# A second buffer for each expert's first up-projection chunk, carved from merged SBUF scratch, with the tensor loop unrolled by expert pairs and two waits moved

A Trainium2 kernel in raw Bass, reviewed for correctness before it was run.

## The reference

~~~python
import jax, jax.numpy as jnp
from jax import lax
import numpy as np
D_MODEL = 1024
BATCH = 1
SEQ = 256
DEPTH = 1
HEAD_DIM = 64
DIL_GROUPS = ((128, 1), (512, 4), (2048, 16))
DIL_HEADS_PER_GROUP = 4
DIL_HEADS = DIL_HEADS_PER_GROUP * len(DIL_GROUPS)
DIL_OUT = DIL_HEADS_PER_GROUP * HEAD_DIM
SB_HEADS = 8
SB_OUT = SB_HEADS * HEAD_DIM
ROPE_THETA = 500000.0
ROPE_DIMS = HEAD_DIM // 4
Q_BLOCK = 128
N_EXPERTS = 32
TOP_K = 4
D_EXPERT = D_MODEL
SWIGLU_ALPHA = 1.702
SWIGLU_LIMIT = 7.0
MOE_BLOCK = 256
NORM_EPS = 1e-6
NEG_INF = -1e30
IN_COLS = 3 * DIL_HEADS * HEAD_DIM + 3 * SB_HEADS * HEAD_DIM + 2 * D_MODEL
kernel_name = "hybrid_dilated_stickbreaking_moe_layer"
def rms_norm(x, gain):
    xf = x.astype(jnp.float32)
    y = xf * lax.rsqrt(jnp.mean(xf * xf, axis=-1, keepdims=True) + NORM_EPS)
    return (y * gain.astype(jnp.float32)).astype(x.dtype)
def partial_rope(t, positions):
    half = ROPE_DIMS // 2
    inv_freq = ROPE_THETA ** (-(jnp.arange(half, dtype=jnp.float32) * 2.0 / ROPE_DIMS))
    ang = positions.astype(jnp.float32)[..., None] * inv_freq
    cos = jnp.cos(ang)[:, :, None, :]
    sin = jnp.sin(ang)[:, :, None, :]
    tr = t[..., :ROPE_DIMS].astype(jnp.float32)
    t1, t2 = tr[..., :half], tr[..., half:]
    rot = jnp.concatenate([t1 * cos - t2 * sin, t2 * cos + t1 * sin], axis=-1)
    return jnp.concatenate([rot.astype(t.dtype), t[..., ROPE_DIMS:]], axis=-1)
def dilated_group_attention(q, k, v, window, dilation):
    b, s, h, hd = q.shape
    r = dilation
    n_back = window // dilation
    length = s // r
    nb = -(-length // Q_BLOCK)
    lp = nb * Q_BLOCK
    def to_sub(t):
        t = t.reshape(b, length, r, h, hd).transpose(0, 2, 1, 3, 4)
        t = jnp.pad(t, ((0, 0), (0, 0), (0, lp - length), (0, 0), (0, 0)))
        return t.reshape(b, r, nb, Q_BLOCK, h, hd).astype(jnp.float32)
    def with_prev(t):
        prev = jnp.pad(t, ((0, 0), (0, 0), (1, 0), (0, 0), (0, 0), (0, 0)))[:, :, :-1]
        return jnp.concatenate([prev, t], axis=3)
    qs = to_sub(q)
    kc = with_prev(to_sub(k))
    vc = with_prev(to_sub(v))
    scores = jnp.einsum('brnqhd,brnkhd->brnhqk', qs, kc) * (hd ** -0.5)
    blk = jnp.arange(nb)[:, None, None]
    qi = jnp.arange(Q_BLOCK)[None, :, None] + Q_BLOCK
    ki = jnp.arange(2 * Q_BLOCK)[None, None, :]
    dist = qi - ki
    valid = (dist >= 0) & (dist <= n_back) & (blk * Q_BLOCK + ki - Q_BLOCK >= 0)
    scores = jnp.where(valid[None, None, :, None], scores, NEG_INF)
    m = jnp.max(scores, axis=-1, keepdims=True)
    p = jnp.exp(scores - m)
    den = jnp.sum(p, axis=-1)
    out = jnp.einsum('brnhqk,brnkhd->brnqhd', p, vc) / jnp.swapaxes(den, -1, -2)[..., None]
    lse = jnp.swapaxes(m[..., 0] + jnp.log(den), -1, -2)
    def from_sub(t):
        t = t.reshape((b, r, lp) + t.shape[4:])[:, :, :length]
        return jnp.swapaxes(t, 1, 2).reshape((b, s) + t.shape[3:])
    return from_sub(out), from_sub(lse)
def dilated_mixture(q, k, v):
    outs, lses = [], []
    for g, (window, dilation) in enumerate(DIL_GROUPS):
        sl = slice(g * DIL_HEADS_PER_GROUP, (g + 1) * DIL_HEADS_PER_GROUP)
        o, l = dilated_group_attention(q[:, :, sl], k[:, :, sl], v[:, :, sl], window, dilation)
        outs.append(o)
        lses.append(l)
    outs = jnp.stack(outs)
    alpha = jax.nn.softmax(jnp.stack(lses), axis=0)
    return jnp.sum(alpha[..., None] * outs, axis=0)
def stick_breaking_attention(q, k, v):
    b, s, h, hd = q.shape
    nb = s // Q_BLOCK
    qb = jnp.moveaxis(q.reshape(b, nb, Q_BLOCK, h, hd), 1, 0).astype(jnp.float32)
    kf = k.astype(jnp.float32)
    vf = v.astype(jnp.float32)
    key_idx = jnp.arange(s)
    def one_block(args):
        q_blk, i = args
        z = jnp.einsum('bqhd,bkhd->bhqk', q_blk, kf) * (hd ** -0.5)
        t = i * Q_BLOCK + jnp.arange(Q_BLOCK)
        causal = key_idx[None, :] < t[:, None]
        log_beta = jax.nn.log_sigmoid(z)
        log_not = jnp.where(causal, -jax.nn.softplus(z), 0.0)
        suffix = lax.cumsum(log_not, axis=3, reverse=True) - log_not
        weights = jnp.where(causal, jnp.exp(log_beta + suffix), 0.0)
        return jnp.einsum('bhqk,bkhd->bqhd', weights, vf)
    out = lax.map(one_block, (qb, jnp.arange(nb)))
    return jnp.moveaxis(out, 0, 1).reshape(b, s, h, hd)
def hybrid_mixer(h, positions, w_in, w_branch_a, w_branch_b, w_out):
    b, s, _ = h.shape
    widths = [DIL_HEADS * HEAD_DIM] * 3 + [SB_HEADS * HEAD_DIM] * 3 + [D_MODEL, D_MODEL]
    cuts = [int(v) for v in np.cumsum(widths)[:-1]]
    proj = h @ w_in
    qa, ka, va, qb, kb, vb, ga, gb = jnp.split(proj, cuts, axis=-1)
    qa = partial_rope(qa.reshape(b, s, DIL_HEADS, HEAD_DIM), positions)
    ka = partial_rope(ka.reshape(b, s, DIL_HEADS, HEAD_DIM), positions)
    va = va.reshape(b, s, DIL_HEADS, HEAD_DIM)
    ya = dilated_mixture(qa, ka, va).reshape(b, s, DIL_OUT).astype(h.dtype) @ w_branch_a
    yb = stick_breaking_attention(qb.reshape(b, s, SB_HEADS, HEAD_DIM),
                                  kb.reshape(b, s, SB_HEADS, HEAD_DIM),
                                  vb.reshape(b, s, SB_HEADS, HEAD_DIM)).reshape(b, s, SB_OUT).astype(h.dtype) @ w_branch_b
    merged = jax.nn.sigmoid(ga) * ya + jax.nn.sigmoid(gb) * yb
    return merged @ w_out
def clamped_swiglu(hu):
    x_glu = jnp.minimum(hu[..., ::2], SWIGLU_LIMIT)
    x_lin = jnp.clip(hu[..., 1::2], -SWIGLU_LIMIT, SWIGLU_LIMIT)
    return x_glu * jax.nn.sigmoid(SWIGLU_ALPHA * x_glu) * (x_lin + 1.0)
def moe_ffn(h, w_router, b_router, w_up, b_up, w_down, b_down):
    b, s, d = h.shape
    n_tok = b * s
    xf = h.reshape(n_tok, d)
    logits = (xf @ w_router + b_router).astype(jnp.float32)
    top_val, top_idx = lax.top_k(logits, TOP_K)
    top_w = jax.nn.softmax(top_val, axis=-1)
    n_assign = n_tok * TOP_K
    flat_e = top_idx.reshape(-1)
    flat_tok = jnp.arange(n_assign, dtype=jnp.int32) // TOP_K
    order = jnp.argsort(flat_e, stable=True)
    e_sorted = flat_e[order]
    counts = jnp.bincount(flat_e, length=N_EXPERTS)
    padded = (counts + MOE_BLOCK - 1) // MOE_BLOCK * MOE_BLOCK
    pad_end = jnp.cumsum(padded)
    pad_start = pad_end - padded
    start = jnp.cumsum(counts) - counts
    dest = pad_start[e_sorted] + jnp.arange(n_assign) - start[e_sorted]
    n_blocks = -(-n_assign // MOE_BLOCK) + N_EXPERTS
    n_slots = n_blocks * MOE_BLOCK
    tok_buf = jnp.full((n_slots,), n_tok, jnp.int32).at[dest].set(flat_tok[order])
    gate_buf = jnp.zeros((n_slots,), jnp.float32).at[dest].set(top_w.reshape(-1)[order])
    block_expert = jnp.minimum(jnp.searchsorted(pad_end, jnp.arange(n_blocks) * MOE_BLOCK, side='right'),
                               N_EXPERTS - 1)
    x_pad = jnp.concatenate([xf, jnp.zeros((1, d), xf.dtype)], axis=0)
    def expert_chunk(args):
        toks, e = args
        hu = x_pad[toks] @ w_up[e] + b_up[e]
        return clamped_swiglu(hu) @ w_down[e] + b_down[e]
    ys = lax.map(expert_chunk, (tok_buf.reshape(n_blocks, MOE_BLOCK), block_expert))
    ys = ys.reshape(n_slots, d).astype(jnp.float32) * gate_buf[:, None]
    out = jnp.zeros((n_tok + 1, d), jnp.float32).at[tok_buf].add(ys)[:n_tok]
    return out.reshape(b, s, d).astype(h.dtype)
def setup_inputs(seed: int = 0) -> dict:
    key = jax.random.key(seed)
    ks = jax.random.split(key, 24)
    def normal(k, shape, scale):
        return jax.random.normal(k, shape, jnp.float32) * scale
    L, D, E, F = DEPTH, D_MODEL, N_EXPERTS, D_EXPERT
    positions = (jnp.arange(SEQ, dtype=jnp.int32)[None, :]
                 + jax.random.randint(ks[2], (BATCH, 1), 0, 4096, dtype=jnp.int32))
    return {
        "x": normal(ks[0], (BATCH, SEQ, D), 1.0),
        "c": normal(ks[1], (BATCH, D), 1.0),
        "positions": positions,
        "ada_w": normal(ks[3], (L, D, 6 * D), D ** -0.5),
        "ada_b": normal(ks[4], (L, 6 * D), 0.01),
        "norm_mix_pre": 1.0 + normal(ks[5], (L, D), 0.05),
        "norm_mix_post": 1.0 + normal(ks[6], (L, D), 0.05),
        "norm_ffn_pre": 1.0 + normal(ks[7], (L, D), 0.05),
        "norm_ffn_post": 1.0 + normal(ks[8], (L, D), 0.05),
        "w_in": normal(ks[9], (L, D, IN_COLS), D ** -0.5),
        "w_branch_a": normal(ks[10], (L, DIL_OUT, D), DIL_OUT ** -0.5),
        "w_branch_b": normal(ks[11], (L, SB_OUT, D), SB_OUT ** -0.5),
        "w_out": normal(ks[12], (L, D, D), D ** -0.5),
        "w_router": normal(ks[13], (L, D, E), D ** -0.5),
        "b_router": normal(ks[14], (L, E), 0.01),
        "w_up": normal(ks[15], (L, E, D, 2 * F), D ** -0.5),
        "b_up": normal(ks[16], (L, E, 2 * F), 0.01),
        "w_down": normal(ks[17], (L, E, F, D), F ** -0.5),
        "b_down": normal(ks[18], (L, E, D), 0.01),
    }
def reference(x, c, positions, ada_w, ada_b, norm_mix_pre, norm_mix_post, norm_ffn_pre, norm_ffn_post,
              w_in, w_branch_a, w_branch_b, w_out, w_router, b_router, w_up, b_up, w_down, b_down):
    for layer in range(DEPTH):
        mod = (jax.nn.silu(c) @ ada_w[layer] + ada_b[layer]).astype(x.dtype)
        shift1, scale1, gate1, shift2, scale2, gate2 = jnp.split(mod[:, None, :], 6, axis=-1)
        h = rms_norm(x, norm_mix_pre[layer]) * (1.0 + scale1) + shift1
        y = hybrid_mixer(h, positions, w_in[layer], w_branch_a[layer], w_branch_b[layer], w_out[layer])
        x = (x + gate1 * rms_norm(y, norm_mix_post[layer])).astype(x.dtype)
        h = rms_norm(x, norm_ffn_pre[layer]) * (1.0 + scale2) + shift2
        y = moe_ffn(h, w_router[layer], b_router[layer], w_up[layer], b_up[layer], w_down[layer], b_down[layer])
        x = (x + gate2 * rms_norm(y, norm_ffn_post[layer])).astype(x.dtype)
    return x
_drawn_inputs = setup_inputs
def setup_inputs(seed=0):
    import zlib
    import numpy as np
    out = dict(_drawn_inputs(seed))
    spreads = {}
    factors = {'b_up': 8.0, 'b_down': 8.0}
    for name, (base, spread) in spreads.items():
        noise = np.random.default_rng([zlib.crc32(name.encode()), seed]).standard_normal(out[name].shape)
        drawn = base * np.exp(spread * noise) if base else spread * noise
        out[name] = __import__('jax').numpy.asarray(drawn.astype(out[name].dtype))
    for name, factor in factors.items():
        out[name] = (out[name] * factor).astype(out[name].dtype)
    return out
~~~

## The kernel before

This version passed the check below.

Parts that the change does not touch are left out, as marked.

~~~python
from contextlib import ExitStack
import numpy as np
import concourse.bass as bass
from concourse import mybir
ALU = mybir.AluOpType
ACT = mybir.ActivationFunctionType
F32 = mybir.dt.float32
I32 = mybir.dt.int32
AX_X = mybir.AxisListType.X
ds = bass.ds
P = 128
D = 1024
KT = D // P
T = 256
TT = T // P
HD = 64
NG, SLOTS = 3, 4
DIL_W = NG * SLOTS * HD
SB_H = 8
SB_W = SB_H * HD
QA, KA, VA = 0, DIL_W, 2 * DIL_W
QB = 3 * DIL_W
KB, VB = QB + SB_W, QB + 2 * SB_W
GA = QB + 3 * SB_W
GB = GA + D
HALF = 8
E = 32
TOPK = 4
F = 1024
FT = F // P
LIMIT, ALPHA = 7.0, 1.702
EPS = 1e-6
SCALE = HD ** -0.5
NEG = -1e30
CW = 512
RING = 6
PASSES = [[(4, 0)], [(2, 0)], [(1, 0)], [(1, 0), (4, 128)], [(1, 0), (2, 128)], [(1, 0), (1, 128)]]
CLASS_FROM = [33, 65, 129, 161, 193]
SUB = 4
TRI = 384
C_ID = 0
C_EPS = C_ID + P
C_SEL = C_EPS + 1
C_FREQ = C_SEL + 1
C_FIRST = C_FREQ + HALF
C_ONE, C_LE, C_GE, C_ST, C_NG, C_IOTA = (C_FIRST + i * P for i in range(6))
C_MASK = C_IOTA + T
C_I32 = C_MASK + NG * P + NG * T
C_I64 = C_I32 + P
C_STACK = C_I64 + P
C_W = C_STACK + E
R_ADAB, R_G = 0, 48
R_C = R_G + 4 * KT
R_N = R_C + KT
def constants():
# ... lines 56 to 63 left out
    c[:, C_IOTA:C_IOTA + T] = np.arange(T)[None, :]
    at = C_MASK
    for tt in range(TT):
        for window, dil in ((128, 1), (512, 4), (2048, 16)):
            dist = (tt * P + i)[:, None] - np.arange((tt + 1) * P)[None, :]
            ok = (dist >= 0) & (dist <= window) & (dist % dil == 0)
            c[:, at:at + dist.shape[1]] = np.where(ok, 0.0, NEG)
            at += dist.shape[1]
    freq = (500000.0 ** (-(np.arange(HALF, dtype=np.float32) * 2.0 / (2 * HALF)))).astype(np.float32)
    c[:, C_FREQ:C_FREQ + HALF] = freq[None, :]
# ... lines 74 to 77 left out
    c[:, C_STACK:C_STACK + E] = i[:, None] % E == np.arange(E)[None, :]
    return c
def two_pi_parts():
    a = np.float32(6.28125)
    b = np.float32(np.round((2 * np.pi - float(a)) * 2.0 ** 20) / 2.0 ** 20)
    return float(a), float(b), float(np.float32(2 * np.pi - float(a) - float(b)))
class Units:
    def __init__(self, full, free):
        self.full, self.free, self.count, self.place = full, free, [0] * 8, {}
    def add(self, name, bank):
        self.place[name] = (bank, self.count[bank])
        self.count[bank] += 1
    def bank(self, name):
        return self.place[name][0]
    def wait_free(self, eng, name):
        b, n = self.place[name]
        if not isinstance(n, int) or n > 0:
            eng.wait_ge(self.free[b], n)
    def wait_full(self, eng, name):
        b, n = self.place[name]
        eng.wait_ge(self.full[b], n + 1)
    def wait_read(self, eng, name):
        b, n = self.place[name]
        eng.wait_ge(self.free[b], n + 1)
def layer_kernel(nc, a, out):
    ctx = ExitStack()
    with ctx:
        def sb(name, width, dt=F32, rows=P):
            return ctx.enter_context(nc.sbuf_tensor(name, [rows, width], dt))
        def sem(name):
            return ctx.enter_context(nc.semaphore(name))
        ring = sb("ring", RING * KT * CW)
        cst = sb("cst", C_W)
        x_res = sb("x_res", TT * D)
        xn = sb("xn", TT * D)
        hT = sb("hT", KT * T)
        arena = sb("arena", 14848)
        yaT = sb("yaT", 2 * T)
        ybT = sb("ybT", 4 * T)
        grow = sb("grow", D)
        b_down_sb = sb("b_down_sb", D, rows=E)
        bup = sb("bup", CW)
        silu_rep = sb("silu_rep", KT * 32)
        w_router_sb = sb("w_router_sb", KT * E)
        cols = sb("cols", R_N)
        mod = sb("mod", 48)
        small = sb("small", 96)
        rope = sb("rope", 6 * TT * HALF)
        pos_i = sb("pos_i", TT, I32)
        small_rows = sb("small_rows", P, rows=R_N)
        b_router_sb = sb("b_router_sb", E, rows=1)
        cls_i = sb("cls_i", E + 1, I32)
        ident = cst[:, C_ID:C_ID + P]
        ones = cst[:, C_ONE:C_ONE + P]
        tri_le = cst[:, C_LE:C_LE + P]
        tri_ge = cst[:, C_GE:C_GE + P]
        iota = cst[:, C_IOTA:C_IOTA + T]
        def slot(g):
            s = g % RING
            return ring[:, s * KT * CW:(s + 1) * KT * CW]
        def chunk(g, width=CW, kt=KT):
            return slot(g)[:, 0:kt * width].rearrange("p (k n) -> p k n", k=kt)
        x3 = x_res[:, :].rearrange("p (t d) -> p t d", t=TT)
        xn3 = xn[:, :].rearrange("p (t d) -> p t d", t=TT)
        hT3 = hT[:, :].rearrange("p (k t) -> p k t", k=KT)
        def region(at, shape):
            n = int(np.prod(shape))
            v = arena[:, at:at + n]
            if len(shape) == 2:
                v = v.rearrange("p (x y) -> p x y", x=shape[0])
            elif len(shape) == 3:
                v = v.rearrange("p (x y z) -> p x y z", x=shape[0], y=shape[1])
            return v
        qk = region(0, (TT, 2 * DIL_W))
        vtok = region(3072, (TT, DIL_W + SB_W))
        qkT = region(5632, (12, T))
        sbT = region(8704, (8, T))
        gates = region(10752, (16, T))
        sbw = region(10752, (10, TRI))
        prob = xn[:, 0:NG * P + NG * T]
        probT = region(8704, (NG, TRI))
        merged = region(0, (KT, T))
        brw = region(2048, (4, T))
        h2 = region(0, (TT, D))
        XT = region(2048, (KT, T))
        hid = region(4096, (2, 4 * CW // 2))
        hidT = region(6144, (2, D))
        Y = region(8192, (2, D))
        S = region(10240, (TT, T))
        Sg = region(10752, (2, TT * P))
        GT = region(11264, (2, T))
        GTg = {4: hT[:, 0:4 * T].rearrange("p (g t) -> p g t", g=4),
               2: hT[:, 4 * T:6 * T].rearrange("p (g t) -> p g t", g=2)}
        xw = region(11776, (8, T))
        pick = yaT[:, :].rearrange("p (c m) -> p c m", c=4)
        lg = region(13824, (8, TT * E))
        posm = region(14336, (TT, E + 1))
        gate = region(14336 + 2 * (E + 1), (TT, E + 1))
        top = region(14336 + 4 * (E + 1), (TT, 8))
        posm2 = region(14336 + 4 * (E + 1) + 16, (TT, E + 1))
        gT = region(14592, (T,))
        lpT = region(10240, (T,))
        row2 = region(4096, (D,))
        def junk(tt):
            return arena[:, 8192 + tt * D:8192 + (tt + 1) * D]
        diag1 = hT[:, 0:D]
        diag2 = region(2048, (D,))
        psum = ctx.enter_context(nc.psum_tensor("psum", [P, 8 * 512], F32))
        ps = [psum[:, b * 512:(b + 1) * 512] for b in range(8)]
        bank_full = [sem(f"bank_full{b}") for b in range(8)]
        bank_free = [sem(f"bank_free{b}") for b in range(8)]
        slot_full = [sem(f"slot_full{s}") for s in range(RING)]
        ld_cst, ld_rows, ld_x, ld_pos, ld_small = map(sem, (
            "ld_cst", "ld_rows", "ld_x", "ld_pos", "ld_small"))
        xn_ready, ec_ready, silu_ready, ang_ready, rope_ready = map(sem, (
            "xn_ready", "ec_ready", "silu_ready", "ang_ready", "rope_ready"))
        rot_done, pick_ready, sb_na, sb_e, sb_ln = map(sem, (
            "rot_done", "pick_ready", "sb_na", "sb_e", "sb_ln"))
        sb_sp, sb_l, sb_w, dl_max, dl_exp = map(sem, (
            "sb_sp", "sb_l", "sb_w", "dl_max", "dl_exp"))
        dl_p, sig_ready, merged_ready, diag_ready, x1_ready = map(sem, (
            "dl_p", "sig_ready", "merged_ready", "diag_ready", "x1_ready"))
        x1n_ready, sel_ready, lexp_ready, lmax_ready, gate_ready = map(sem, (
            "x1n_ready", "sel_ready", "lexp_ready", "lmax_ready", "gate_ready"))
        cls_ready, s_ready, g_ready, sg_ready = map(sem, (
            "cls_ready", "s_ready", "g_ready", "sg_ready"))
        m_ready, act_ready, acc_done, out_ready, stored = map(sem, (
            "m_ready", "act_ready", "acc_done", "out_ready", "stored"))
        rms_ready, sq_ready = map(sem, (
            "rms_ready", "sq_ready"))
        up_full, up_read, dn_full, dn_read, at_full, at_read, gt_full, gt_read, xg_full, xg_read = map(sem, (
            "up_full", "up_read", "dn_full", "dn_read", "at_full", "at_read", "gt_full", "gt_read",
            "xg_full", "xg_read"))
        part_full, part_read, gt_zero = sem("part_full"), sem("part_read"), sem("gt_zero")
        xe_full, xe_read = sem("xe_full"), sem("xe_read")
        chain = sem("chain")
        front = []
        where = {}
# ... lines 216 to 235 left out
        NF = len(front)
# ... lines 237 to 285 left out
        for b in range(4):
            un.add(f"acc{b}", b)
        released = {}
        for name, unit in [(f"ada{m}", f"ar{m}") for m in range(12)] + [("sbq", "sbq1"), ("sbk", "sbk1"),
                           ("sbv", "sbv1"), ("qk0", "qk01"), ("qk1", "qk11"), ("qk2", "qk21"), ("va0", "va01"),
                           ("va1", "va1"), ("gate0", "g1"), ("gate1", "g3"), ("gate2", "g5"), ("gate3", "g7"),
                           ("wa", "br7"), ("wb", "br7"), ("wo0", "y10"), ("wo1", "y11")]:
            b, n = un.place[unit]
            released[name] = (bank_full[b], n + 1)
        names = sorted(where, key=where.get)
        front_fills = [16 * len(range(b, NF, RING)) for b in range(RING)]
        def expert_slot(e, c):
            b = (NF + c) % RING
            return slot(NF + c), slot_full[b], front_fills[b] + (e + 1) * (16 if c < 4 else 64)
        def by_class(eng, cls, body):
            def split(a, b):
                if a == b:
                    return body(a)
                m = (a + b) // 2
                with eng.If(cls <= m):
                    split(a, m)
                with eng.Else():
                    split(m + 1, b)
            split(0, len(PASSES) - 1)
        XG_BANK = ((4, 6, 6, 7), (6, 7, 4, 5))
        XE_BANK = (7, 4, 5, 7)
        def at_bank(n_p, last, u):
            if n_p == 1:
                return (7, 5)[u]
            return (6 if last else 4) + u
        block = ctx.enter_context(nc.Block())
        @block.sync
        def _(sp):
            rows = small_rows
            for r, name, count in ((R_C, "c", KT), (R_ADAB, "ada_b", 48), (R_G, "norm_mix_pre", KT),
                                   (R_G + KT, "norm_mix_post", KT), (R_G + 2 * KT, "norm_ffn_pre", KT),
                                   (R_G + 3 * KT, "norm_ffn_post", KT)):
                sp.dma_start(rows[r:r + count, :], a[name][0].rearrange("(k p) -> k p", p=P)).then_inc(ld_rows, 16)
            sp.dma_start(cst[:, 0:C_FIRST], a["cst"][:, 0:C_FIRST]).then_inc(ld_cst, 16)
            sp.dma_start(x3, a["x"][0].rearrange("(t p) d -> p t d", p=P)).then_inc(ld_x, 16)
            for g, (src, kt, width) in enumerate(front):
                if g >= RING:
                    sp.wait_ge(*released[names[g - RING]])
                sp.dma_start(chunk(g, width, kt), src).then_inc(slot_full[g % RING], 16)
            def expert_chunks(e, first):
                for c in range(6):
                    if first:
                        sp.wait_ge(*released[names[NF + c - RING]])
                    elif c < 4:
                        sp.wait_ge(up_full, e * 4 - 3 + c)
                    else:
                        sp.wait_ge(dn_full, e * 2 - 1 + c - 4)
                    to, full, _ = expert_slot(e, c)
                    to = to.rearrange("p (k n) -> p k n", k=KT)
                    if c < 4:
                        src = a["w_up"][0][ds(e, 1), :, c * CW:(c + 1) * CW]
                        sp.dma_start(to, src.rearrange("e (k p) n -> p (e k) n", p=P)).then_inc(full, 16)
                        continue
                    src = a["w_down"][0][ds(e, 1), :, (c - 4) * CW:(c - 3) * CW]
                    src = src.rearrange("e (u h s f) n -> u h f (e s) n", u=2, h=2, s=SUB)
                    for u in range(2):
                        for h in range(2):
                            sp.dma_start(to[h * 64:(h + 1) * 64, u * SUB:(u + 1) * SUB, :],
                                         src[u, h]).then_inc(full, 16)
            expert_chunks(0, True)
            with sp.Fori(1, E) as e:
                expert_chunks(e, False)
            for tt in range(TT):
                sp.wait_ge(out_ready, 2 * (tt + 1))
                sp.dma_start(out[0, tt * P:(tt + 1) * P, :], xn3[:, tt, :]).then_inc(stored, 16)
            sp.wait_ge(stored, 16 * TT)
        @block.tensor
        def _(pe):
            def arrived(name):
                g = where[name]
                pe.wait_ge(slot_full[g % RING], 16 * (g // RING + 1))
                return g
            def fill(name, steps):
                un.wait_free(pe, name)
# ... lines 365 to 372 left out
            def bank(name):
                return ps[un.bank(name)]
            def tok_unit(name, w, tt, width=CW, col=0, last=True, first=True):
                o = bank(name)[:, col:col + width]
                return [(o, hT3[:, k, tt * P:(tt + 1) * P], w[:, k, 0:width], k == 0, k == KT - 1) for k in range(KT)]
            def chan_unit(name, w, m0):
                r = []
                for m in range(2):
                    c0 = (m0 + m) * P
                    r += [(bank(name)[:, m * T:(m + 1) * T], w[:, k, c0:c0 + P], hT3[:, k, :], k == 0, k == KT - 1)
                          for k in range(KT)]
                return r
            def ada_part(unit, ms, rows_sb):
                def rows(m):
# ... lines 387 to 390 left out
                def columns(n, m):
# ... lines 392 to 394 left out
                    for q in range(4):
                        ins = pe.matmul(bank(unit)[:, 4 * n + q:4 * n + q + 1],
                                        rows_sb[:, m % 2 * CW + q * P:m % 2 * CW + (q + 1) * P],
                                        cst[:, C_SEL:C_SEL + 1], start=True, stop=True, skip_group_check=True)
                    return ins
                pe.wait_ge(silu_ready, 1)
                for n, m in enumerate(ms):
# ... lines 402 to 408 left out
            for q in range(4):
                if q == 0:
                    pe.wait_ge(xn_ready, 1)
                turn(f"hT{q}", [(ps[q][:, i * T + tt * P:i * T + (tt + 1) * P],
                                 xn3[:, tt, (2 * q + i) * P:(2 * q + i + 1) * P], ident)
                                for i in range(2) for tt in range(TT)])
            ada_part("ada_a", range(4), grow)
            for n in ("sbq", "sbk"):
                g = arrived(n)
                for m in range(2):
                    steps = chan_unit(f"{n}{m}", chunk(g), 2 * m)
                    if n == "sbq" and m == 0:
                        un.wait_free(pe, "sbq0")
                        for k in range(KT - 1):
# ... lines 423 to 553 left out
            for q in range(4):
                turn(f"h2T{q}", [(ps[4 + q][:, i * T + tt * P:i * T + (tt + 1) * P],
                                  xn3[:, tt, (2 * q + i) * P:(2 * q + i + 1) * P], ident)
                                 for i in range(2) for tt in range(TT)])
            pe.wait_ge(ld_small, 64)
# ... lines 559 to 565 left out
            def turn_back(tt):
                for hf in range(2):
                    n = f"hb{tt}{hf}"
                    turn(n, [(bank(n)[:, k * P:(k + 1) * P], hT3[:, 4 * hf + k, tt * P:(tt + 1) * P], ident)
                             for k in range(4)])
            turn_back(0)
            un.wait_read(pe, "lpart")
            fill("logit", [s for tt in range(TT) for s in
                           [(ps[3][:, tt * E:(tt + 1) * E], lpT[:, tt * P:(tt + 1) * P], cst[:, C_STACK:C_STACK + E],
                             True, False),
                            (ps[3][:, tt * E:(tt + 1) * E], cst[0:1, C_ONE:C_ONE + P], b_router_sb[0:1, :],
                             False, True)]])
            turn_back(1)
            pe.wait_ge(sel_ready, 1)
            sel = lg[:, 2, :]
            fill("rank", [(ps[1][:, 0:E], tri_le, sel[:, 0:E], True, True),
                          (ps[1][:, E:2 * E], ones, sel[:, 0:E], True, False),
                          (ps[1][:, E:2 * E], tri_le, sel[:, E:2 * E], False, True),
                          (ps[1][:, 2 * E:3 * E], ones, sel[:, 0:E], True, False),
                          (ps[1][:, 2 * E:3 * E], ones, sel[:, E:2 * E], False, True)])
            spread("grow2a", 2, diag2, 0)
            spread("grow2b", 2, diag2, 1)
            pe.wait_ge(gate_ready, 1)
            turn("gateT", [(ps[2][0:E, tt * P:(tt + 1) * P], gate[:, tt, 0:E], ident) for tt in range(TT)])
            un.wait_read(pe, "gateT")
            for b in range(4):
# ... lines 592 to 597 left out
            un.wait_read(pe, "grow2a")
            un.wait_read(pe, "grow2b")
            pe.wait_ge(cls_ready, 1)
            def gather(b, q, first, end):
                for i in range(2):
                    for tt in range(TT):
                        ins = pe.matmul(ps[b][:, i * T:i * T + end - first], h2[:, tt, (2 * q + i) * P:(2 * q + i + 1) * P],
                                        S[:, tt, first:end], start=(tt == 0), stop=(tt == 1), skip_group_check=True)
                return ins
            pe.wait_ge(s_ready, 1)
            for q in range(4):
                gather(4 + q, q, 0, P).then_inc(xg_full, 1)
            with pe.Fori(0, E) as e:
                cls = pe.value_load(cls_i[0:1, ds(e, 1)])
                def body(k):
                    passes = PASSES[k]
                    n_p = len(passes)
                    n = passes[-1][1] + P // passes[-1][0]
                    def groups(bank_, lhsT, rhs, G, first, last):
                        M, W = P // G, CW // G
                        for g in range(G):
                            ins = pe.matmul(bank_[g * M:(g + 1) * M, 0:W], lhsT, rhs[:, g * W:(g + 1) * W],
                                            start=first, stop=last, skip_group_check=True)
                        return ins
                    two = n_p == 2
                    pe.wait_ge(xg_read, 4 * e + 4)
                    for p in range(n_p):
                        for tt in range(TT):
                            ins = pe.transpose(ps[6][:, p * T + tt * P:p * T + (tt + 1) * P],
                                               Sg[:, p, tt * P:(tt + 1) * P], ident)
                    ins.then_inc(gt_full, 1)
                    if two:
                        for q in range(4):
                            if q == 3:
                                pe.wait_ge(xe_read, 4 * e + 1)
                            gather(XE_BANK[q], q, P, n).then_inc(xe_full, 1)
                        pe.wait_ge(xe_read, 4 * e + 4)
                    else:
                        pe.sem_inc(xe_full, 4)
                    pe.wait_ge(gt_read, e + 1)
                    pe.wait_ge(pick_ready, e + 1)
                    for c in range(4):
                        w, full, at = expert_slot(e, c)
                        w = w.rearrange("p (k n) -> p k n", k=KT)
                        pe.wait_ge(full, at)
                        for p, (G, t0) in enumerate(passes):
                            last = p == n_p - 1
                            if c >= 2:
                                pe.wait_ge(up_read if last else part_read, e * (4 if last else 8) + c - 1)
                            b = ps[(4 if last else 6) + c % 2]
                            groups(b, pick[:, c, 0:P // G], bup[:, :], G, True, False)
                            for kk in range(KT):
                                ins = groups(b, XT[:, kk, t0:t0 + P // G], w[:, kk, :], G, False, kk == KT - 1)
                            ins.then_inc(up_full if last else part_full, 1)
                    pe.wait_ge(s_ready, e + 2)
                    if not two:
                        pe.wait_ge(up_read, 4 * e + 3)
                        for q in range(2):
                            gather(XG_BANK[0][q], q, 0, P).then_inc(xg_full, 1)
                    pe.wait_ge(act_ready, 8 * e + 4 * n_p)
                    for p, (G, _) in enumerate(passes):
                        last = p == n_p - 1
                        hk = hid[:, p, 0:4 * CW // 2 // G].rearrange("p (n f) -> p n f", f=P)
                        for u in range(2):
                            for q in range(SUB // G):
                                ins = pe.transpose(ps[at_bank(n_p, last, u)][:, q * P:(q + 1) * P],
                                                   hk[:, u * (SUB // G) + q, :], ident)
                            ins.then_inc(at_full if last else part_full, 1)
                    if not two:
                        pe.wait_ge(xg_read, 4 * e + 6)
                        gather(XG_BANK[0][2], 2, 0, P).then_inc(xg_full, 1)
                    pe.wait_ge(at_read, 2 * e + 2)
                    for d in range(2):
                        w, full, at = expert_slot(e, 4 + d)
                        w = w.rearrange("p (k n) -> p k n", k=KT)
                        pe.wait_ge(full, at)
                        for p, (G, _) in enumerate(passes):
                            last = p == n_p - 1
                            M = P // G
                            b = ps[(4 if last else 6) + d]
                            for kk in range(FT):
                                ins = groups(b, hidT[:, p, kk * M:(kk + 1) * M], w[:, kk, :], G, kk == 0, kk == FT - 1)
                            ins.then_inc(dn_full if last else part_full, 1)
                    if two:
                        pe.wait_ge(part_read, 8 * e + 8)
                        for q in range(2):
                            gather(XG_BANK[1][q], q, 0, P).then_inc(xg_full, 1)
                    else:
                        gather(XG_BANK[0][3], 3, 0, P).then_inc(xg_full, 1)
                    pe.wait_ge(dn_read, 2 * e + 2)
                    for p, (G, _) in enumerate(passes):
                        W = CW // G
                        for g in range(G):
                            for tt in range(TT):
                                gates_ = (GT[:, p, :] if G == 1 else GTg[G][:, g, :])[:, tt * P:(tt + 1) * P]
                                for d in range(2):
                                    ins = pe.matmul(ps[2 * tt + d][:, g * W:(g + 1) * W], gates_,
                                                    Y[:, p, d * W:(d + 1) * W],
                                                    start=False, stop=True, skip_group_check=True)
                    ins.then_inc(acc_done, 1)
                    if two:
                        for q in range(2, 4):
                            gather(XG_BANK[1][q], q, 0, P).then_inc(xg_full, 1)
                    if n_p == 1:
                        pe.sem_inc(part_full, 8)
                by_class(pe, cls, body)
        @block.scalar
        def _(act):
            for tt in range(TT):
                act.dma_start(pos_i[:, tt:tt + 1], a["positions"][0, tt * P:(tt + 1) * P].rearrange(
                    "(p o) -> p o", o=1)).then_inc(ld_pos, 16)
            act.wait_ge(ld_x, 16)
            n_sq = [0]
            def root_mean_square(src, tt, dst, junk):
                n_sq[0] += 1
                act.activation(junk, src, ACT.Square, accum_out=small[:, dst + tt:dst + tt + 1]).then_inc(sq_ready, 1)
                act.wait_ge(sq_ready, n_sq[0])
                act.activation(small[:, dst + tt:dst + tt + 1], small[:, dst + tt:dst + tt + 1], ACT.Sqrt,
                               scale=1.0 / D, bias=cst[:, C_EPS:C_EPS + 1]).then_inc(rms_ready, 1)
# ... lines 717 to 723 left out
            def copy_out(name, dst, src=None):
                un.wait_full(act, name)
                b = ps[un.bank(name)]
                ins = act.activation(dst, b[:, :] if src is None else src, ACT.Copy)
                ins.then_inc(bank_free[un.bank(name)], 1)
            def two(ap):
                return ap.rearrange("p a b -> p (a b)")
            def ada_rows(ms, to):
                for m in ms:
                    copy_out(f"ar{m}", to[:, m % 2 * CW:(m % 2 + 1) * CW])
            ada_rows(range(4), grow)
            act.dma_start(cst[:, C_FIRST:], a["cst"][:, C_FIRST:]).then_inc(ld_cst, 16)
# ... lines 736 to 758 left out
            for h in range(SB_H + 2):
                if h < len(dil):
                    n, tt, c = dil[h]
                    dst = qk[:, tt, c * CW:(c + 1) * CW] if c < 3 else vtok[:, tt, 0:CW]
                    copy_out(n, dst)
                elif h == len(dil):
                    copy_out("va1", vtok[:, :, CW:DIL_W], ps[un.bank("va1")][:, :].rearrange("p (t n) -> p t n", t=TT))
                if h < SB_H:
                    sb_exp(h)
                if 1 <= h <= SB_H:
                    sb_weights(h - 1)
                if h >= 2 and h % 2 == 1:
                    sb_copy((h - 2) // 2)
            for u in range(6):
# ... lines 773 to 815 left out
            copy_out("gateT", gT[0:E, :], ps[un.bank("gateT")][0:E, 0:T])
            def rows_out(b, q, first, end):
                return act.activation(XT[:, 2 * q:2 * q + 2, first:end],
                                      ps[b][:, :].rearrange("p (i t) -> p i t", i=2)[:, :, 0:end - first], ACT.Copy)
            act.wait_ge(cls_ready, 1)
            for q in range(4):
                act.wait_ge(xg_full, q + 1)
                rows_out(4 + q, q, 0, P).then_inc(xg_read, 1)
            act.wait_ge(gt_zero, 1)
            with act.Fori(0, E) as e:
                cls = act.value_load(cls_i[0:1, ds(e, 1)])
                def body(k):
# ... lines 828 to 831 left out
                    for p, (G, _) in enumerate(passes):
                        for g in range(G):
                            r = slice(g * P // G, (g + 1) * P // G)
                            ins = act.activation(GT[:, p, :] if G == 1 else GTg[G][r, g, :],
                                                 ps[6][r, p * T:(p + 1) * T], ACT.Copy)
                    ins.then_inc(gt_read, 1)
                    if n_p == 2:
                        for q in range(4):
# ... lines 840 to 849 left out
                    for q in range(4):
                        act.wait_ge(xg_full, 4 * e + q + 5)
                        rows_out(XG_BANK[n_p - 1][q], q, 0, P).then_inc(xg_read, 1)
                    if n_p == 1:
# ... lines 854 to 860 left out
        def _(v):
# ... lines 862 to 946 left out
            def sb_third(h):
                un.wait_full(v, f"c{h}")
                L = sbw[:, 8 + h % 2, :]
# ... lines 950 to 1083 left out
            link(v.reciprocal(small[:, 54:56], small[:, 52:54]))
            link(v.memset(arena[:, 14336:14336 + 4 * (E + 1)], 0.0))
            link(v.memset(posm2, 0.0))
            for tt in range(TT):
# ... lines 1088 to 1106 left out
            def one_hot(e, cls):
                for tt in range(TT):
                    ins = v.tensor_scalar(S[:, tt, :], iota, posm[:, tt, ds(e, 1)], None, ALU.is_equal)
                def gated(k):
                    for p, (G, t0) in enumerate(PASSES[k]):
                        slots = cst[:, {1: C_IOTA, 2: C_I64, 4: C_I32}[G]:][:, 0:P]
                        for tt in range(TT):
                            ins = v.tensor_scalar(Sg[:, p, tt * P:(tt + 1) * P], slots,
                                                  (posm2 if t0 else posm)[:, tt, ds(e, 1)],
                                                  gate[:, tt, ds(e, 1)], ALU.is_equal, ALU.mult)
                    ins.then_inc(s_ready, 1)
                by_class(v, cls, gated)
            v.wait_ge(cls_ready, 1)
            one_hot(0, v.value_load(cls_i[0:1, 0:1]))
            un.wait_full(v, "hb11")
            v.memset(hT[:, 0:6 * T], 0.0).then_inc(gt_zero, 1)
            v.wait_ge(ld_small, 64)
            with v.Fori(0, E) as e:
                cls = v.value_load(cls_i[0:1, ds(e, 1)])
                v.wait_ge(xg_full, 4 * e + 4)
                v.wait_ge(gt_full, e + 1)
                v.wait_ge(xe_full, 4 * e + 4)
                v.tensor_copy(pick, ident[:, ds(e * 4, 4)].rearrange("p (c m) -> p c m", m=1).broadcast_to(
                    [P, 4, P])).then_inc(pick_ready, 1)
                one_hot(e + 1, v.value_load(cls_i[0:1, ds(e + 1, 1)]))
                def body(k):
                    passes = PASSES[k]
                    n_p = len(passes)
                    def clamped(j):
                        c, p = j // n_p, j % n_p
                        last = p == n_p - 1
                        W = CW // passes[p][0]
                        if j >= 2:
                            v.wait_ge(act_ready, 8 * e + j - 1)
                        v.wait_ge(up_full if last else part_full, e * (4 if last else 8) + c + 1)
                        b = ps[(4 if last else 6) + c % 2][:, 0:W].rearrange("p (n two) -> p two n", two=2)
                        v.tensor_scalar(xw[:, j % 2, 0:W // 2], b[:, 0, :], LIMIT, None, ALU.min).then_inc(g_ready, 1)
                        v.tensor_scalar(xw[:, 2 + j % 2, 0:W // 2], b[:, 1, :], LIMIT, -LIMIT, ALU.min,
                                        ALU.max).then_inc(up_read if last else part_read, 1)
                    def finish(j):
                        c, p = j // n_p, j % n_p
# ... lines 1148 to 1151 left out
                        v.wait_ge(m_ready, 8 * e + j + 1)
                        to = hid[:, p, c // 2 * 2 * h:(c // 2 + 1) * 2 * h].rearrange("p (q c f) -> p q c f", c=2, f=64)
                        v.scalar_tensor_tensor(out=to[:, :, c % 2, :],
                                               in0=xw[:, 2 + j % 2, 0:h].rearrange("p (q f) -> p q f", f=64), scalar=1.0,
                                               in1=xw[:, 6 + j % 2, 0:h].rearrange("p (q f) -> p q f", f=64),
# ... lines 1157 to 1166 left out
                    for p, (G, _) in enumerate(passes):
                        last = p == n_p - 1
                        M, Q = P // G, SUB // G
                        for u in range(2):
                            v.wait_ge(at_full if last else part_full, e * (2 if last else 8) + u + (1 if last else 5))
                            v.tensor_copy(
                                hidT[:, p, u * 4 * M:(u + 1) * 4 * M].rearrange("p (g q t) -> p q g t", g=G, q=Q),
                                ps[at_bank(n_p, last, u)][:, 0:Q * P].rearrange("p (q g t) -> p q g t", q=Q, g=G)
                            ).then_inc(at_read if last else part_read, 1)
                    for d in range(2):
                        for p, (G, _) in enumerate(passes):
                            last = p == n_p - 1
                            W = CW // G
                            v.wait_ge(dn_full if last else part_full, e * (2 if last else 8) + d + (1 if last else 7))
                            v.tensor_copy(Y[:, p, d * W:(d + 1) * W], ps[(4 if last else 6) + d][:, 0:W]).then_inc(
                                dn_read if last else part_read, 1)
                    if n_p == 1:
                        v.sem_inc(part_read, 8)
# ... lines 1185 to 1194 left out
_OUT = (1, T, D)
def kernel(**inputs):
    import concourse.bacc as _bacc
    from concourse.bass_utils import run_bass_kernel_spmd as _run
    nc = _bacc.Bacc("TRN2", target_bir_lowering=False, num_devices=1)
    arrays, a = {}, {}
    for name, value in list(inputs.items()) + [("cst", constants())]:
        v = np.ascontiguousarray(value)
        arrays[f"in_{name}"] = v
        a[name] = nc.dram_tensor(f"in_{name}", v.shape, mybir.dt.from_np(v.dtype), kind="ExternalInput").ap()
    out = nc.dram_tensor("out_0", _OUT, F32, kind="ExternalOutput").ap()
# ... lines 1206 to 1209 left out
~~~

## The change

The change lets the DMA queue fetch the first `w_up` chunk of an expert one expert earlier. `xn` and `arena` become views of one tensor, `h2` moves to where `Y` was, and `Y` shares `hid`, which frees a contiguous 4096-column `spare` buffer. Even experts keep the ring slot for chunk 0 and odd experts use `spare`, so the SP and PE loops run over pairs. The PE also starts the up projection of a one-pass expert before the gate copy finishes, and `pick` is built earlier on the vector engine.

~~~diff
--- before.py
+++ after.py
@@ -108,11 +108,10 @@
             return ctx.enter_context(nc.semaphore(name))
         ring = sb("ring", RING * KT * CW)
         cst = sb("cst", C_W)
         x_res = sb("x_res", TT * D)
-        xn = sb("xn", TT * D)
         hT = sb("hT", KT * T)
-        arena = sb("arena", 14848)
+        area = sb("area", TT * D + 14848)
         yaT = sb("yaT", 2 * T)
         ybT = sb("ybT", 4 * T)
         grow = sb("grow", D)
         b_down_sb = sb("b_down_sb", D, rows=E)
@@ -126,8 +125,11 @@
         pos_i = sb("pos_i", TT, I32)
         small_rows = sb("small_rows", P, rows=R_N)
         b_router_sb = sb("b_router_sb", E, rows=1)
         cls_i = sb("cls_i", E + 1, I32)
+        xn = area[:, 0:TT * D]
+        arena = area[:, TT * D:]
+        spare = area[:, 0:KT * CW]
         ident = cst[:, C_ID:C_ID + P]
         ones = cst[:, C_ONE:C_ONE + P]
         tri_le = cst[:, C_LE:C_LE + P]
         tri_ge = cst[:, C_GE:C_GE + P]
@@ -157,13 +159,13 @@
         prob = xn[:, 0:NG * P + NG * T]
         probT = region(8704, (NG, TRI))
         merged = region(0, (KT, T))
         brw = region(2048, (4, T))
-        h2 = region(0, (TT, D))
+        h2 = region(8192, (TT, D))
         XT = region(2048, (KT, T))
         hid = region(4096, (2, 4 * CW // 2))
         hidT = region(6144, (2, D))
-        Y = region(8192, (2, D))
+        Y = hid
         S = region(10240, (TT, T))
         Sg = region(10752, (2, TT * P))
         GT = region(11264, (2, T))
         GTg = {4: hT[:, 0:4 * T].rearrange("p (g t) -> p g t", g=4),
@@ -186,8 +188,9 @@
         ps = [psum[:, b * 512:(b + 1) * 512] for b in range(8)]
         bank_full = [sem(f"bank_full{b}") for b in range(8)]
         bank_free = [sem(f"bank_free{b}") for b in range(8)]
         slot_full = [sem(f"slot_full{s}") for s in range(RING)]
+        spare_full = sem("spare_full")
         ld_cst, ld_rows, ld_x, ld_pos, ld_small = map(sem, (
             "ld_cst", "ld_rows", "ld_x", "ld_pos", "ld_small"))
         xn_ready, ec_ready, silu_ready, ang_ready, rope_ready = map(sem, (
             "xn_ready", "ec_ready", "silu_ready", "ang_ready", "rope_ready"))
@@ -294,10 +297,15 @@
             released[name] = (bank_full[b], n + 1)
         names = sorted(where, key=where.get)
         front_fills = [16 * len(range(b, NF, RING)) for b in range(RING)]
         def expert_slot(e, c):
+            pair, odd = e
             b = (NF + c) % RING
-            return slot(NF + c), slot_full[b], front_fills[b] + (e + 1) * (16 if c < 4 else 64)
+            if c == 0:
+                if odd:
+                    return spare, spare_full, (pair + 1) * 16
+                return slot(NF), slot_full[b], front_fills[b] + (pair + 1) * 16
+            return slot(NF + c), slot_full[b], front_fills[b] + (pair * 2 + odd + 1) * (16 if c < 4 else 64)
         def by_class(eng, cls, body):
             def split(a, b):
                 if a == b:
                     return body(a)
@@ -326,17 +334,22 @@
             for g, (src, kt, width) in enumerate(front):
                 if g >= RING:
                     sp.wait_ge(*released[names[g - RING]])
                 sp.dma_start(chunk(g, width, kt), src).then_inc(slot_full[g % RING], 16)
-            def expert_chunks(e, first):
+            def expert_chunks(pair, odd, first=False, second=False):
+                e = pair * 2 + odd
                 for c in range(6):
                     if first:
                         sp.wait_ge(*released[names[NF + c - RING]])
+                    elif c == 0 and second:
+                        un.wait_full(sp, "h2T3")
+                    elif c == 0:
+                        sp.wait_ge(up_full, e * 4 - 7)
                     elif c < 4:
                         sp.wait_ge(up_full, e * 4 - 3 + c)
                     else:
                         sp.wait_ge(dn_full, e * 2 - 1 + c - 4)
-                    to, full, _ = expert_slot(e, c)
+                    to, full, _ = expert_slot((pair, odd), c)
                     to = to.rearrange("p (k n) -> p k n", k=KT)
                     if c < 4:
                         src = a["w_up"][0][ds(e, 1), :, c * CW:(c + 1) * CW]
                         sp.dma_start(to, src.rearrange("e (k p) n -> p (e k) n", p=P)).then_inc(full, 16)
@@ -346,11 +359,13 @@
                     for u in range(2):
                         for h in range(2):
                             sp.dma_start(to[h * 64:(h + 1) * 64, u * SUB:(u + 1) * SUB, :],
                                          src[u, h]).then_inc(full, 16)
-            expert_chunks(0, True)
-            with sp.Fori(1, E) as e:
-                expert_chunks(e, False)
+            expert_chunks(0, 0, first=True)
+            expert_chunks(0, 1, second=True)
+            with sp.Fori(1, E // 2) as pair:
+                for odd in range(2):
+                    expert_chunks(pair, odd)
             for tt in range(TT):
                 sp.wait_ge(out_ready, 2 * (tt + 1))
                 sp.dma_start(out[0, tt * P:(tt + 1) * P, :], xn3[:, tt, :]).then_inc(stored, 16)
             sp.wait_ge(stored, 16 * TT)
@@ -606,9 +621,10 @@
                 return ins
             pe.wait_ge(s_ready, 1)
             for q in range(4):
                 gather(4 + q, q, 0, P).then_inc(xg_full, 1)
-            with pe.Fori(0, E) as e:
+            def expert(pair, odd):
+                e = pair * 2 + odd
                 cls = pe.value_load(cls_i[0:1, ds(e, 1)])
                 def body(k):
                     passes = PASSES[k]
                     n_p = len(passes)
@@ -631,14 +647,14 @@
                             if q == 3:
                                 pe.wait_ge(xe_read, 4 * e + 1)
                             gather(XE_BANK[q], q, P, n).then_inc(xe_full, 1)
                         pe.wait_ge(xe_read, 4 * e + 4)
+                        pe.wait_ge(gt_read, e + 1)
                     else:
                         pe.sem_inc(xe_full, 4)
-                    pe.wait_ge(gt_read, e + 1)
                     pe.wait_ge(pick_ready, e + 1)
                     for c in range(4):
-                        w, full, at = expert_slot(e, c)
+                        w, full, at = expert_slot((pair, odd), c)
                         w = w.rearrange("p (k n) -> p k n", k=KT)
                         pe.wait_ge(full, at)
                         for p, (G, t0) in enumerate(passes):
                             last = p == n_p - 1
@@ -651,8 +667,9 @@
                             ins.then_inc(up_full if last else part_full, 1)
                     pe.wait_ge(s_ready, e + 2)
                     if not two:
                         pe.wait_ge(up_read, 4 * e + 3)
+                        pe.wait_ge(gt_read, e + 1)
                         for q in range(2):
                             gather(XG_BANK[0][q], q, 0, P).then_inc(xg_full, 1)
                     pe.wait_ge(act_ready, 8 * e + 4 * n_p)
                     for p, (G, _) in enumerate(passes):
@@ -667,9 +684,9 @@
                         pe.wait_ge(xg_read, 4 * e + 6)
                         gather(XG_BANK[0][2], 2, 0, P).then_inc(xg_full, 1)
                     pe.wait_ge(at_read, 2 * e + 2)
                     for d in range(2):
-                        w, full, at = expert_slot(e, 4 + d)
+                        w, full, at = expert_slot((pair, odd), 4 + d)
                         w = w.rearrange("p (k n) -> p k n", k=KT)
                         pe.wait_ge(full, at)
                         for p, (G, _) in enumerate(passes):
                             last = p == n_p - 1
@@ -700,8 +717,11 @@
                             gather(XG_BANK[1][q], q, 0, P).then_inc(xg_full, 1)
                     if n_p == 1:
                         pe.sem_inc(part_full, 8)
                 by_class(pe, cls, body)
+            with pe.Fori(0, E // 2) as pair:
+                for odd in range(2):
+                    expert(pair, odd)
         @block.scalar
         def _(act):
             for tt in range(TT):
                 act.dma_start(pos_i[:, tt:tt + 1], a["positions"][0, tt * P:(tt + 1) * P].rearrange(
@@ -1122,13 +1142,14 @@
             v.memset(hT[:, 0:6 * T], 0.0).then_inc(gt_zero, 1)
             v.wait_ge(ld_small, 64)
             with v.Fori(0, E) as e:
                 cls = v.value_load(cls_i[0:1, ds(e, 1)])
+                v.wait_ge(xg_full, 4 * e + 1)
+                v.tensor_copy(pick, ident[:, ds(e * 4, 4)].rearrange("p (c m) -> p c m", m=1).broadcast_to(
+                    [P, 4, P])).then_inc(pick_ready, 1)
                 v.wait_ge(xg_full, 4 * e + 4)
                 v.wait_ge(gt_full, e + 1)
                 v.wait_ge(xe_full, 4 * e + 4)
-                v.tensor_copy(pick, ident[:, ds(e * 4, 4)].rearrange("p (c m) -> p c m", m=1).broadcast_to(
-                    [P, 4, P])).then_inc(pick_ready, 1)
                 one_hot(e + 1, v.value_load(cls_i[0:1, ds(e + 1, 1)]))
                 def body(k):
                     passes = PASSES[k]
                     n_p = len(passes)
~~~

## The check

The check is the build for the chip, then a run in the instruction-level simulator with its race detector on. The run must end, and the outputs must be finite and agree with the reference within bounds. The ways it can end:

A. it passes
B. a data race: two accesses to the same memory (SBUF, PSUM or DRAM) that nothing orders, a PSUM bank conflict among them
C. a semaphore race: a wait that different increments can meet, or an increment or clear that is not ordered with a wait and can change what the wait sees
D. deadlock or hang: instructions wait on each other for ever, whether the build finds the cycle, the simulator stops, or the run times out
E. NaN or inf turns up in an output or on the way
F. wrong values: finite, but they differ from the reference by more than the check allows
G. a read of memory that was never written or still holds another tile's data, or an access out of bounds
H. the build refuses the kernel: no space, an operand or instruction that the hardware rules do not allow, or a check of the builder such as low-precision accumulation
I. the chip stops the program with an error

## The review, before the run

**Space.** `area` is 2048 + 14848 = 16896 columns, exactly what `xn` and `arena` used together. `spare` is `area[:, 0:4096]`, which is `xn` plus arena 0..2047. `XT` starts at arena 2048, so it is clear of `spare`. `h2` at 8192..10239 ends where `S` begins.

**First fill of `spare`.** Its earlier tenants include `qk` and `merged` (arena) and `prob` and the normalised rows (`xn`). The last visible PE reads of `xn3` are the `h2T` transposes, and SP waits `un.wait_full(sp, "h2T3")`. The `w_out` matmuls that read `merged` come earlier on the PE. The Trainium skill's TensorE page says matmuls complete in program order, so this one signal covers them all. `h2T3` depends on no expert load, so no cycle arises.

**Refills.** `up_full` rises four per expert. Chunk 0 of expert e reuses the buffer of e-2 and needs 4(e-2)+1 = 4e-7, which is `e * 4 - 7`: 1 for e=2 and 5 for e=3. Chunks 1..3 keep 4e-3+c. Expert 1 takes `second` only for c=0, and its c=1 waits for 2.

**Arrival counts.** `spare_full` gets 16 per pair and PE waits `(pair + 1) * 16`. The even slot waits `front_fills[b] + (pair + 1) * 16`. Other slots use `pair * 2 + odd + 1`, which is the old e+1. Two fills of one buffer are never in flight together, because the refill waits for the matmul that waited on the previous fill. The last fill is expert 31; no other fill trails it.

**`Y = hid`.** Both shapes are (2, 1024).
- Within an expert, the vector engine has waited `at_full`/`part_full` for every transpose of `hid` before it writes `Y`.
- Across experts, `finish` for e+1 follows `clamped`, which waits for `up_full` or `part_full` from matmuls issued after the accumulation that reads `Y`. The wait for 8(e+1)+1 on `part_full` needs a real e+1 increment even after `pe.sem_inc(part_full, 8)`.

**`h2` over `junk`: least trust.** `junk(tt)` starts at arena 8192, now `h2`. The x1 squares precede the chain x1n, `h2T`, `hb`, so `h2` is written later. At the end, a two-pass expert 31 gathers from `h2` after `acc_done`, so `acc_done` alone would not protect a final square into `junk`. ACT, the engine that runs `root_mean_square`, first waits `xg_full, 4 * e + q + 5`, which reaches 132 and covers every gather. The final ACT lines are not shown, but they follow that loop.

**Output in `xn3`.** Expert 31's reads of `spare` precede its `up_full`, which the vector engine waits for before leaving its loop, so its output writes come later.

**Moved `gt_read` wait.** With one pass, up uses banks 4 and 5 while ACT reads bank 6. The first bank-6 write is the gather with `XG_BANK[0][1]`, and `gt_read` is now waited just before it. The accumulation that reads `GT` is later still. With two passes, the wait still precedes writes to banks 6 and 7. `XT` is guarded by `xg_read, 4 * e + 4`.

**Moved `pick`.** Gather 4e+1 is issued after all up matmuls of e-1, the previous readers of `pick`. `S` and `Sg` keep their waits on `xg_full`, `gt_full` and `xe_full`.

**Progress.** PE posts `gt_full` and `xe_full` before it waits for `pick_ready`. `pick_ready` needs only gathers already issued, and SP waits only on past experts.

**Build.** `e = pair * 2 + odd` is affine, like existing `e * 4 - 3 + c` and `ds(e + 1, 1)`. Slicing an AP again is already done. One semaphore is added. The doubled PE body has sequential value loads; register pressure is a small risk.

**Numerics.** The arithmetic is the same. `spare` is filled completely before it is read.

Chances: A 86%, B 6%, C 1%, D 2%, E 1%, F 2%, G 0.5%, H 1%, I 0.5%.

Forecast: A

## The result

The version passed the check.

## Which parts matter

Each of these was run through the same check:

- the change without its part at lines 704 to 1130 (from `@block.scalar`) of the kernel before: deadlocked ("DeadlockException: Deadlock detected! / simulate(): machine quiescent with 6 timeline(s) still parked — deadlock: /   core 0 I-131: parked on SemWait { wait: SyncWait { sync_type: semaphore, id: 164, ant_name: Some("up_full"), wait_mode: sem_ge_imm, wait_value: Some(2), wait_reg: None }, receive_overhead_ns: 0 }")

## Why

**What the run decides.** The part left out, lines 704 to 1130, holds two edits. One is the new PE loop inserted before `@block.scalar`, with its call `expert(pair, odd)`. The other is the moved `pick` copy on the vector engine.

Without the loop, `expert` is defined and never called. The PE stream ends after the four opening gathers, so the line `ins.then_inc(up_full if last else part_full, 1)` never executes. SP loads expert 0, passes `un.wait_full(sp, "h2T3")` for expert 1's chunk 0, and then meets `sp.wait_ge(up_full, e * 4 - 3 + c)` with e=1, c=1. That wait is 4-3+1 = 2, the value in the message. The waiter is SP in `expert_chunks(0, 1, second=True)`. The increments it needs belong to PE work after those gathers, which was never emitted.

The run does not show that the `pick` move is needed. With `pick` in its old place, PE still posts `gt_full` and `xe_full` before `pe.wait_ge(pick_ready, e + 1)`, so reading finds no cycle (not run).

**Refill of the two chunk-0 buffers.** Experts e and e-2 share a buffer. The wait `sp.wait_ge(up_full, e * 4 - 7)` equals 4(e-2)+1, which means expert e-2 has finished its first chunk. With several passes only the last pass raises `up_full`, so every pass has finished. SP has already waited for `up_full` 4(e-1)-3+3 = 4e-4 at chunk 3 of expert e-1, so a smaller value here would not let the DMA overwrite weights still being read. Keeping `e * 4 - 3` would be safe but would lose the early fetch (both not run).

**Arrival counts.** `spare_full` rises by 16 per pair, and PE waits `(pair + 1) * 16`. With the general formula `(pair * 2 + odd + 1)`, PE would want 32 for expert 1 while one fill gives 16. SP would go on to expert 2, chunk 1, and wait for `up_full` 6, while PE had raised only 4. Neither could move (not run).

**Space under `spare`.** It covers `xn` and arena columns 0 to 2047. The old `h2` sat exactly there and is read by gathers to the last expert. Moving it is therefore required; otherwise fills of `spare` and `h2` would share columns and spoil each other (not run). The first fill waits for the last shown transposes of `xn3`. Earlier `merged` readers on PE are covered by PE order.

**`Y = hid`.** The vector engine copies the transposes of `hid` for all passes into `hidT` before it writes `Y`. The next expert's `hid` writes follow a wait on `up_full` or `part_full` from matmuls issued after the accumulation that reads `Y`.

**The later `gt_read` wait.** For one pass, up matmuls use banks 4 and 5 while ACT reads bank 6. `pe.wait_ge(gt_read, e + 1)` now stands just before the gathers that include bank 6. Placing it after them would take this guard from that bank; whether `pe.wait_ge(up_read, 4 * e + 3)`, which may depend on later ACT work in lines left out, orders the bank anyway is not settled (not run). For two passes, up uses banks 6 and 7 as well, so the wait stays ahead of the chunk loop.

**`pick` one step earlier.** From expert 1 on, `xg_full` reaches 4e+1 only through a gather issued after all up matmuls of e-1, the readers of the old `pick`.

**Not settled.** The pass confirms the whole with these inputs. Which of the six pass lists ran is not shown. The writers of `h2` and the final squares into `junk` are in lines left out; their order rests on the pass.

## On a chip

The simulator pass leaves open how the kernel runs on a chip, including whether the earlier fetch saves any time; nothing shown measures that. The Trainium skill's page "PSUM — Partial Sum Buffer" says that two engines in one bank and quadrant at once raise an error and can spoil data, so the order between ACT's reads of bank 6 and the PE's next writes to it matters there as well; that order rests on the code.

## The review in hindsight

The forecast was right. One deciding step was the count `(pair + 1) * 16`, matched against one fill of `spare` per pair; `e * 4 - 7` was rightly read as 4(e-2)+1, the first chunk of the expert that last used the same buffer, though SP's earlier wait at chunk 3 of expert e-1 already covers it.

The review also looked past `acc_done` at the end of the loop. It noticed that a two-pass expert 31 still gathers from `h2` afterwards, and found the wait on `xg_full` up to 132 that covers it. It said openly that the final ACT lines were not shown.

One slip did no harm: with two passes the extra gathers of `XE_BANK` write bank 7 before the `gt_read` wait, so that wait does not precede every write to banks 6 and 7, but ACT's gate copies read bank 6 alone. The review spent few words on the rewritten PE loop, which is the part whose removal deadlocked, but that loop is complete in the code.

## What to carry to other kernels

When one of several ring slots becomes a pair of alternating buffers, recompute both sides with numbers: the refill wait must cover the last use two trips back, and each buffer's arrival count must rise once per pair. When a loop body is moved into a function, check that it is called on the engine whose increments others wait for; without the call here, SP parked at `up_full` 2. When scratch is reassigned, list for each new overlap the last reader and the last writer of the old tenant and the wait that covers each.
